# A change to a kernel

A Trainium2 kernel in raw Bass. Each change is traced through the code before it is run; then its result is given, and at the end why.

## The inputs

From the reference program:

~~~python
D_MODEL = 1024
BATCH = 1
SEQ = 1024
DEPTH = 1
D_MIX = D_MODEL
D_RWKV = D_MIX // 2
D_CONV = D_MIX - D_RWKV
HEAD_DIM = 64
N_RWKV_HEADS = D_RWKV // HEAD_DIM
N_CONV_GROUPS = D_CONV // HEAD_DIM
W_LORA = 32
A_LORA = 32
V_LORA = 32
G_LORA = 96
CONV_WIDTH = 31
FFN_CONV_WIDTH = 3
D_FF = 2816
GLU_COLS = 2 * D_CONV
RWKV_COLS = 3 * D_RWKV + W_LORA + A_LORA + G_LORA
COLS_FIRST = GLU_COLS + RWKV_COLS
COLS_REST = COLS_FIRST + V_LORA
RMS_EPS = 1e-6
LN_EPS = 1e-5
GN_EPS = 64e-5
CHUNK = 64
N_META = 16
PAD = CHUNK - N_META
A_KDIM = 128
A_HEADS = D_MODEL // A_KDIM
A_FDIM = A_HEADS * A_KDIM
A_WIDTH = D_MODEL // 2
A_VDIM = A_WIDTH // A_HEADS
POOL_WINDOWS = (2, 4, 8, 16)
B_GROUPS = 4
B_WIDTH = D_MODEL // 2
B_GDIM = B_WIDTH // B_GROUPS
N_BRANCH = 2
SPLITS = (A_FDIM, 2 * A_FDIM, 2 * A_FDIM + A_WIDTH, 2 * A_FDIM + 2 * A_WIDTH,
          2 * A_FDIM + 2 * A_WIDTH + B_WIDTH, 2 * A_FDIM + 2 * A_WIDTH + B_WIDTH + D_MODEL)
CONV_W = 3
EPS = 1e-6
def setup_inputs(seed=0):
    out = dict(first_inputs(seed))
    for name, value in second_inputs(seed + 1).items():
        if name != "x":
            out[name + "_2"] = value
    return out
def setup_inputs(seed=0):
    import zlib
    import numpy as np
    out = dict(_drawn_inputs(seed))
    spreads = {}
    factors = {'decay_up': 3.453,
     'lnx_b': 8.0,
     'cconv_b': 4.359,
     'cln_b': 8.0,
     'ffn_conv_b': 6.46,
     'meta_tokens_2': 4.113,
     'lb_logits_2': 3.359,
     'norm1_g_2': 2.817,
     'b_f_2': 8.0,
     'head_norm_g_2': 5.998,
     'conv_b_2': 64.0,
     'pool_scale_2': 2.812,
     'norm2_g_2': 8.0}
    for name, (base, spread) in spreads.items():
        noise = np.random.default_rng([zlib.crc32(name.encode()), seed]).standard_normal(out[name].shape)
        drawn = base * np.exp(spread * noise) if base else spread * noise
        out[name] = __import__('jax').numpy.asarray(drawn.astype(out[name].dtype))
    for name, factor in factors.items():
        out[name] = (out[name] * factor).astype(out[name].dtype)
    return out
~~~

## The kernel

This version passes the check below. Parts that the changes do not touch are left out, as marked.

~~~python
import itertools
from collections import namedtuple
from contextlib import ExitStack
import concourse.bass as bass
from concourse import mybir
import numpy as np
ALU = mybir.AluOpType
ACT = mybir.ActivationFunctionType
AX = mybir.AxisListType
F32 = mybir.dt.float32
F32R = mybir.dt.float32r
P = 128
T = 1024
D = 1024
KD = D // P
NT = T // P
META = 16
T2 = T + META
# ... lines 19 to 21 left out
THIRD = -(-T2 // 6) * 2
THIRDS = [(0, THIRD), (THIRD, THIRD), (2 * THIRD, T2 - 2 * THIRD)]
BY_TILES = [(0, META + 3 * P), (META + 3 * P, 3 * P), (META + 6 * P, 2 * P)]
H = 8
# ... lines 26 to 28 left out
PAIRS = H // 2
# ... lines 30 to 39 left out
def param_rows():
    pieces, first, row = [], {}, 0
    for name, rows in PARAMS:
        first[name] = row
# ... lines 44 to 50 left out
PIECES, FIRST, ROWS = param_rows()
# ... lines 52 to 71 left out
    at, first = 0, {}
    for name, a in out.items():
        first[name] = (at, a.shape[1])
        at += a.shape[1]
    return np.ascontiguousarray(np.concatenate(list(out.values()), axis=1).astype(np.float32)), first
CONSTS, CONST_AT = shape_constants()
class Made:
    def __init__(self, sem, names):
        self.sem, self.names, self.before, self.turn, self.next = sem, list(names), list(names), len(names), 0
    def order(self, names):
        self.before, self.names = self.names, list(names)
# ... lines 83 to 110 left out
LOW = 3584
WOUT_SMALL = 17920
class Scope:
# ... lines 114 to 123 left out
        first = -(-self.at // 128) * 128 if dt == F32R else -(-self.at // 32) * 32
        self.at = first + 4 * int(np.prod(shape[1:]))
        return self.nc.alloc_sbuf_tensor_at(f"{self.tag}_{name}", shape, dt, offset=first)
    def ps(self, name, shape, dt=F32):
        return self.ctx.enter_context(self.nc.psum_tensor(f"{self.tag}_{name}", shape, dt))
    def sem(self, name):
        handle = self.nc.alloc_semaphore(f"{self.tag}_{name}")
        self.used.append(handle)
        return handle
    def block(self):
        return self.ctx.enter_context(self.nc.Block())
def clear_semaphores(nc):
    nc.clear_and_free_semaphores(Scope.used)
    Scope.used = []
    nc.all_engine_barrier()
Stage = namedtuple("Stage", "sync gpsimd tensor scalar vector")
Join = namedtuple("Join", "drained x_ready lo_ready stored")
First = namedtuple("First", "first_load first_hi first_dense second_dense rest_of_second")
FirstProjection = namedtuple("FirstProjection", "first_load first_hi first_lo first_product")
Projected = namedtuple("Projected", "product_ready lo_ready psum_free tapped seeded")
Quarter0 = namedtuple("Quarter0", "load gpsimd tensor scalar vector")
Branch = namedtuple("Branch", "raw w_hi w_lo gates oa ob")
Mixed = namedtuple("Mixed", "o_lo_ready w_lo_ready product_ready gated mix_lo_ready")
EarlyWout = namedtuple("EarlyWout", "w raw w_hi w_lo hi lo sources")
FirstWout = namedtuple("FirstWout", "first_hi")
FirstUp = namedtuple("FirstUp", "first_load second_load first_hi first_lo first_dense second_dense early_hi early_lo "
# ... lines 150 to 176 left out
def first_norm(nc, ins, consts, table, ident, turned, x_src, gain, hi, lo, col_mu, col_landed, following):
    with Scope(nc, "norm1", at=TOKENS1) as s:
# ... lines 179 to 195 left out
        def sync(sp):
            def load_x(i):
                sp.dma_start(x[:, i, :], x_src[:, i, :]).then_inc(x_landed[i], 16)
            load_x(0)
            sp.dma_start(ident[:], const_of(consts, "ident")).then_inc(ident_landed, 16)
# ... lines 201 to 243 left out
        def vector(dve):
# ... lines 245 to 250 left out
            def split(i):
                dve.wait_ge(hi_ready, i + 1)
                nc.vector.tensor_tensor(lo[:, :, columns(i)], turned[i % 2][:], hi[:, :, columns(i)].bitcast(F32),
                                        ALU.subtract).then_inc(lo_ready, 1)
# ... lines 255 to 268 left out
            nc.vector.tensor_copy(table[:, 0:ROWS], row_bank.rearrange("p a b -> p (a b)")[:, 0:ROWS]).then_inc(
# ... lines 270 to 296 left out
class Stream:
    def __init__(self, s, projected, spare):
        self.raw = s.sb("w_raw", [P, KD, P])
        self.spare = spare.sb("w_raw_spare", [P, KD, P])
        self.hi = s.sb("w_hi", [P, 2, KD, P], F32R)
        self.lo = s.sb("w_lo", [P, 2, KD, P], F32R)
# ... lines 303 to 310 left out
    def load(self, sp, n, slot, src, first=False):
# ... lines 312 to 322 left out
    def split_lo(self, eng, tensor_tensor, n, slot, m=P):
        eng.wait_ge(self.hi_ready, n + 1)
        tensor_tensor(self.lo[:, slot, :, 0:m], self.raw_of(n, m),
                                self.hi[:, slot, :, 0:m], ALU.subtract).then_inc(self.lo_ready, 1)
# ... lines 327 to 334 left out
def first_projections(nc, ins, table, col_mu, col_landed, hi, lo, c, rkv, low, conv, projected, quarter0):
# ... lines 336 to 338 left out
    order = [("low", 0, 64), ("low", 1, 96)] + [("rkv", n, P) for n in (4, 5, 6, 7, 0, 1, 2, 3, 8, 9, 10, 11)]
    steps = GLU + len(order)
    between = [15, 14, 14, 6] + [6, 6, 7, 6, 6, 5, 6, 7, 6, 0, 6, 6, 5, 0]
    with Scope(nc, "proj1", at=WEIGHTS1) as s:
# ... lines 343 to 360 left out
        def first_load(sp, n):
            st.load(sp, n, n, source(n), first=True)
        def first_hi(act, n):
# ... lines 364 to 392 left out
        def scalar(act):
# ... lines 394 to 406 left out
            def seed(f):
                act.wait_ge(st.psum_free, 2 * f + 2)
                column, bias = FIRST["cconv_w"] + f, FIRST["cconv_b"] + f
                nc.scalar.activation(conv[:, f, :], c[:, f, 0:T], ACT.Identity, scale=table[:, column:column + 1],
                                     bias=table[:, bias:bias + 1]).then_inc(projected.seeded, 1)
# ... lines 412 to 467 left out
def first_taps(nc, dve, table, c, conv, projected):
    todo = iter([(f, t) for f in range(4) for t in range(min(f, 1), CONVW)])
    def taps(n):
        for f, t in itertools.islice(todo, n):
            column = FIRST["cconv_w"] + 4 * t + f
            if t == 0:
                bias = FIRST["cconv_b"] + f
                nc.vector.tensor_scalar(conv[:, f, :], c[:, f, 0:T], table[:, column:column + 1],
                                        table[:, bias:bias + 1], ALU.mult, ALU.add).then_inc(projected.tapped, 1)
# ... lines 477 to 483 left out
RAWS = 3
EARLY = 4
# ... lines 486 to 506 left out
    order = [(n, 0) for n in ADMIT] + [("lba0", 0), ("lba1", 0)]
# ... lines 508 to 523 left out
def early_wout_buffers(nc, w, hi, lo, rkv, conv):
    def at(offset, name, dt=F32R):
        return Scope(nc, "wout1", at=offset).sb(name, [P, D], dt)
    raw = [at(offset, f"raw{e}", F32) for e, offset in enumerate(WOUT1_SLOTS[2 * EARLY:])]
    places = [(WOUT1_SLOTS[2 * n], WOUT1_SLOTS[2 * n + 1]) for n in range(EARLY)]
    places += [(WOUT1_LATE[2 * n], WOUT1_LATE[2 * n + 1]) for n in range(KD - EARLY)]
    w_hi, w_lo = ([at(place[part], f"{name}{k}") for k, place in zip(WOUT1_ORDER, places)]
                  for part, name in enumerate(("w_hi", "w_lo")))
    return EarlyWout(w, raw, w_hi, w_lo, hi, lo, [t[:, f, :] for t in (rkv, conv) for f in range(4)])
def recurrence1(nc, ins, consts, table, ident, rkv, low, c, conv, projected, wout):
    place = quarter_pieces()
    CONSTS_LANDED = 16 * 8
    with Scope(nc, "rec1") as s:
# ... lines 537 to 555 left out
        slots = [WEIGHTS1 + n * KD * P * 4 for n in range(7)]
        lba, xt, lm1, xx, lm0, kk, tt = (at(slots[n]).sb(name, shape) for n, (name, shape) in enumerate((
# ... lines 558 to 608 left out
        def eight(name, q, b):
            tile, row = walked[name]
# ... lines 611 to 639 left out
        def bank(name, q):
# ... lines 641 to 649 left out
        def load(sp):
# ... lines 651 to 654 left out
            for name, tile in masks.items():
                sp.dma_start(tile[:], const_of(consts, name)).then_inc(consts_landed, 16)
            for n, name in enumerate(("before", "upto")):
                sp.dma_start(both[:, n, :], const_of(consts, name)).then_inc(consts_landed, 16)
            for name, tile in (("chunk_run", run_mask0), ("expand", expand0)):
                sp.dma_start(tile[:], const_of(consts, name)).then_inc(consts_landed, 16)
# ... lines 661 to 1240 left out
        def tensor_pieces(pe):
# ... lines 1242 to 1266 left out
            def spread(h, q):
# ... lines 1268 to 1396 left out
            def key_spread(q):
# ... lines 1398 to 1400 left out
                outs = [start_piece(f"kkx{h}", q) for h in range(2)]
# ... lines 1402 to 1586 left out
def project_and_norm(nc, tag, w, hi, lo, x, ident, gain, x_src, following, post_gain=None, x_dst=None,
# ... lines 1588 to 1591 left out
    order = WOUT1_ORDER if early else list(range(KD))
    done = EARLY if early else 0
    with Scope(nc, tag, at=WOUT1_REST if early else STAGE) as s:
        if mixed:
            w_hi, w_lo = ([Scope(nc, tag, at=at).sb(f"{n}{k}", [P, D], F32R)[:] for k, at in enumerate(places)]
                          for n, places in (("w_hi", WOUT2_HI), ("w_lo", WOUT2_LO)))
            raws = Scope(nc, tag, at=WOUT2_RAW)
            raw = [raws.sb(f"raw{e}", [P, D]) for e in range(RAWS)]
            normed = Scope(nc, tag, at=WOUT2_NORMED).sb("normed", [P, 2, D])
            s.at = WOUT2_REST
        else:
            w_hi, w_lo = ([t[order.index(k)][:] for k in range(KD)] for t in (early.w_hi, early.w_lo))
            raw = early.raw
# ... lines 1605 to 1641 left out
        def bank(n):
# ... lines 1643 to 1651 left out
        def first_hi(act):
# ... lines 1653 to 1727 left out
                    pe.wait_ge(following.summed_sem, following.summed(tile_at[summed_tile], "T2"))
# ... lines 1729 to 1864 left out
            following.token_sums(dve, 6, turned_of(tiles - 2), ("T2",))
# ... lines 1866 to 1869 left out
def feed_forward(nc, tag, ins, table, ident, hi, lo, f, second, post_gain, out_dst, x_src=None, gain=None, meta_src=None,
# ... lines 1871 to 1900 left out
    with Scope(nc, tag, at=STAGE if second else STAGE1) as s:
# ... lines 1902 to 1921 left out
        slots = [(w03[0][:, 0], w03[1][:, 0]), (w12[0][:, 0], w12[1][:, 0]), (w12[0][:, 1], w12[1][:, 1]),
# ... lines 1923 to 1929 left out
        row = T2P if second else T
# ... lines 1931 to 1964 left out
        tail = Scope(nc, tag, at=t_at + 4 * D)
# ... lines 1966 to 1970 left out
        tail = Scope(nc, tag, at=LOW)
# ... lines 1972 to 2031 left out
        def first_load(sp):
# ... lines 2033 to 2102 left out
        def plain_split_lo(pool, n):
# ... lines 2104 to 2107 left out
            w, raw = plain_operands(n)
# ... lines 2109 to 2166 left out
        def gpsimd(pool):
            tt = nc.gpsimd.tensor_tensor
# ... lines 2169 to 2256 left out
        def dense(pe, n):
            if second:
                o, first, columns = plain_pieces(0)[min(n, 2)]
                late = columns - P
                piece = (o, first, columns) if n < 2 else (o[:, 0:late], first, late) if n == 2 else (
                    o[:, late:columns], first + late, P)
            else:
                at, columns = ((0, 512), (512, 256), (768, 128), (896, 128))[n]
                piece = (out[0][:, at // 512, at % 512:at % 512 + columns], c0 + at, columns)
            return plain_product(0, [piece])
        def first_dense(pe):
# ... lines 2268 to 2270 left out
        def second_dense(pe):
# ... lines 2272 to 2274 left out
        def tensor(pe):
# ... lines 2276 to 2379 left out
            dense(pe, 3).then_inc(plain_up, 1)
# ... lines 2381 to 2419 left out
        def plain_split_hi(act, n):
# ... lines 2421 to 2424 left out
            w, raw = plain_operands(n)
            nc.scalar.activation(w[0][:], raw[:], ACT.Copy).then_inc(plain_hi, 1)
        def first_hi(act):
            plain_split_hi(act, 0)
        def scalar(act):
# ... lines 2430 to 2432 left out
            def statistics(n, src, scratch, col, sums_sem, std_sem):
                m = src.shape[0]
                activation(scratch, src, ACT.Square, accum_out=sums[0:m, col:col + 1]).then_inc(sums_sem, 1)
# ... lines 2436 to 2627 left out
        def vector(dve):
# ... lines 2629 to 2655 left out
            def split_tile(n):
                dve.wait_ge(hi_ready, n + 1)
                cols = new_columns(n)
                vec.tensor_tensor(new_lo[:, :, cols], turned[(n + 1) % 2][:, :, 0:new_rows(n)], new_hi[:, :, cols].bitcast(F32),
                                  ALU.subtract).then_inc(lo_ready, 1)
# ... lines 2661 to 2692 left out
            def plain_hidden_lo(g):
                dve.wait_ge(plain_hid_hi, g + 1)
                vec.tensor_tensor(hid_lo[:, g % 2, :], staged, hid_hi[:, g % 2, :].bitcast(F32), ALU.subtract).then_inc(
# ... lines 2696 to 2805 left out
            vec.tensor_tensor(hid20[1][:, 1, :], staged, hid20[1][:, 0, :].bitcast(F32), ALU.subtract).then_inc(
# ... lines 2807 to 2839 left out
FULL2 = T2 // P
TAIL2 = T2 - FULL2 * P
LEVELS2 = 7
UNITS = 4
# ... lines 2844 to 2860 left out
    first = 3 * len(FIRST_BLOCKS) + 3 * u + sum(s < u for s in LONGER)
    return list(range(first, first + 3 + (u in LONGER)))
def columns_of_piece(p):
    return BY_TILES[p] if p < 3 else THIRDS[p % 3]
def mixer_pieces():
    order = []
    for n in range(len(FIRST_BLOCKS)):
        order += [("dense", 3 * n + b) for b in range(3)]
        if 2 <= n < 6:
            order += [(f"mapped{b}", n - 2) for b in range(3)]
    for u in range(H * UNITS):
        dense = pieces_of_slot(u)
        spreads = [(f"spread{b}", u // 8 - 1) for b in range(3)] if u % 8 == 1 and u > 8 else []
        order += [("dense", dense[0])] + spreads[0:1]
        if u % 8 == 0:
            order += [(f"vt{b}", u // 8) for b in range(3)]
        order += [("kt", u), ("dense", dense[1])] + spreads[1:2]
        if u and u % 8 == 0:
# ... lines 2879 to 2886 stand in the diff
    w = ins["w_in_2"][0]
    place = mixer_pieces()
    slots = H * UNITS
    tail_pieces = range(pieces_of_slot(slots)[0], 3 * CHUNKS2)
    def piece(block, b):
        return 3 * BLOCKS2.index(block) + b
    with Scope(nc, "mix2", at=STAGE) as s:
        slot = Scope(nc, "mix2", at=SLOT)
        raw = slot.sb("raw", [P, KD, P])
# ... lines 2896 to 2901 left out
        w_hi = [h.sb(f"w_hi{e}", [P, KD, P], F32R) for e, h in enumerate((slot, s))]
        w_lo = [h.sb(f"w_lo{e}", [P, KD, P], F32R) for e, h in enumerate((slot, s))]
# ... lines 2904 to 2926 left out
        sums, part = (carve(1, T2)[:, 0, :] for _ in range(2))
        assert s.at <= SLOT
        sc = s.ps("sc", [P, 2, 512])
        out = s.ps("out", [P, 2, 512])
        e = s.ps("e", [P, BANKS, 512])
        upd = s.ps("upd", [P, 512])
# ... lines 2933 to 2938 left out
        pool_step, diff_ready = s.sem("pool_step"), s.sem("diff_ready")
        f_ready, total_ready, tree_ready, qa_ready, kl_ready = (
            s.sem(n) for n in ("f_ready", "total_ready", "tree_ready", "qa_ready", "kl_ready"))
        sc_ready, masked, paired, added, out_ready, upd_ready, state_ready, o_ready = (
# ... lines 2943 to 2948 stand in the diff
            return P if i < FULL2 else TAIL2
        def tiles_of(u):
            g = u % UNITS
            return [2 * g, 2 * g + 1] + ([FULL2] if g == UNITS - 1 else [])
# ... lines 2953 to 2957 left out
        def number(u, i):
            return (u // UNITS) * TILES2 + i
# ... lines 2960 to 2979 left out
        def bank(name, n):
# ... lines 2981 to 2989 left out
        def await_block_taken(eng, blk):
            for b in (1, 2):
                await_taken(eng, "dense", piece(blk, b))
        def load_raw(sp, n):
            blk = BLOCKS2[n]
            sp.dma_start(raw[:], w[:, blk * P:(blk + 1) * P].rearrange("(k p) m -> p k m", p=P)).then_inc(raw_landed, 16)
        def first_load(sp):
            load_raw(sp, 0)
        def sync(sp):
            for n in range(1, CHUNKS2):
                sp.wait_ge(lo_ready, n)
                load_raw(sp, n)
                if n == 1:
                    sp.wait_ge(join.x_ready, NT)
                    sp.dma_start(rate[:], const_of(consts, "pool_rate")).then_inc(consts_landed, 16)
                    sp.dma_start(w_pool[:], ins["w_pool_2"][0].rearrange("g c d -> c g d")).then_inc(consts_landed, 16)
                    sp.dma_start(masks[:, 1, :], const_of(consts, "eye")).then_inc(consts_landed, 16)
                    sp.dma_start(masks[:, 2:8, :].rearrange("p a b -> p (a b)"), const_of(consts, "levels")).then_inc(
                        consts_landed, 16)
                    sp.dma_start(window[:], const_of(consts, "head_window")).then_inc(consts_landed, 16)
                    sp.dma_start(expand[:], const_of(consts, "expand")).then_inc(consts_landed, 16)
# ... lines 3011 to 3014 left out
        def gpsimd(pool):
            tt = nc.gpsimd.tensor_tensor
            def weight_lo(n):
                pool.wait_ge(hi_ready, n + 1)
                tt(w_lo[n % 2][:], raw[:], w_hi[n % 2][:], ALU.subtract).then_inc(lo_ready, 1)
            def decay_totals(u):
                for l in range(TOTALS):
# ... lines 3022 to 3026 left out
                    tt(total(u, l + 1), whole[:, :, 0], whole[:, :, 1], ALU.mult).then_inc(total_ready, 1)
# ... lines 3028 to 3035 left out
            for u in range(slots):
                if u + 1 < slots:
                    decay_totals(u + 1)
                for p in pieces_of_slot(u):
                    weight_lo_by(p)
# ... lines 3041 to 3047 stand in the diff
                await_piece(act, "dense", 3 * (n - 2) + 2)
                await_piece(act, "dense", 3 * (n - 2) + 1)
            nc.scalar.activation(w_hi[n % 2][:], raw[:], ACT.Copy).then_inc(hi_ready, 1)
        def first_hi(act):
            weight_hi(act, 0)
        def scalar(act):
            activation = nc.scalar.activation
            def evacuate(p):
                blk, (c, m) = BLOCKS2[p // 3], columns_of_piece(p)
                await_piece(act, "dense", p)
                src = bank("dense", p)[:, 0:m]
                if blk >= GS:
# ... lines 3060 to 3062 left out
                    activation(ev[:, store % 2, 0:m], src, ACT.Copy).then_inc(taken("dense", p), 1)
                    await_taken(act, "dense", p)
                    act.dma_start(proj[:, blk - GS, c:c + m], ev[:, store % 2, 0:m]).then_inc(stored[store % 2], 16)
                else:
# ... lines 3067 to 3077 left out
                    elif blk >= FS:
# ... lines 3079 to 3082 left out
                        if h >= 3 and h % 2:
                            await_piece(act, "sum", h // 2 - 1)
# ... lines 3085 to 3091 left out
                    activation(dst[:, c:c + m], src, ACT.Copy).then_inc(taken("dense", p), 1)
# ... lines 3093 to 3100 left out
            def activate_gate(j):
                await_block_taken(act, OS + j)
                activation(oa[:, j, :], oa[:, j, :], ACT.Silu).then_inc(og_active, 1)
# ... lines 3104 to 3114 left out
            def keys_turned(u):
# ... lines 3116 to 3118 left out
                activation(kt[:, u % 2], bank("kt", u)[:, 0:2 * P].rearrange("p (i b) -> p i b", b=P), ACT.Copy).then_inc(
# ... lines 3120 to 3127 left out
            def result(u):
# ... lines 3129 to 3132 left out
                act.wait_ge(out_ready, number(u, tiles_of(u)[-1]) + 1)
                activation(o[hp, (u // 8) % 2, cols_of(u)], out[hp, u % 2, 0:width(u)], ACT.Copy).then_inc(o_ready, 1)
            def squares(j):
                act.wait_ge(o_ready, 8 * (j + 1))
# ... lines 3137 to 3139 left out
            def deviation(j):
                await_piece(act, "sum", j)
# ... lines 3142 to 3146 left out
                last.then_inc(taken("sum", j), 1)
            def branch_weight():
                act.wait_ge(branch_landed, 32)
                activation(branch.w_hi[0][:], branch.raw[0][:], ACT.Copy).then_inc(branch_w_ready, 1)
            def split_ob(k):
                activation(branch.ob[0][:, k, :], ob[:, k, :], ACT.Copy).then_inc(ob_hi_ready, 1)
# ... lines 3153 to 3163 left out
            for u in range(slots):
                dense = pieces_of_slot(u)
# ... lines 3166 to 3173 left out
                evacuate(dense[1])
# ... lines 3175 to 3179 left out
                for p in dense[2:]:
                    evacuate(p)
            evacuate(tail_pieces[0])
            evacuate(tail_pieces[1])
            result(slots - 1)
            squares(PAIRS - 1)
            evacuate(tail_pieces[2])
# ... lines 3187 to 3195 stand in the diff
            for b in range(2):
                act.wait_ge(stored[b], 16 * 24)
        def vector(dve):
            vec = nc.vector
# ... lines 3200 to 3204 left out
            def windows(g):
# ... lines 3206 to 3209 left out
                src, dst, other = p, sums, part
# ... lines 3211 to 3219 left out
                vec.scalar_tensor_tensor(diff[:, g % 2, :], src, 1.0 / 2 ** (g + 1), p, ALU.mult,
                                         ALU.subtract).then_inc(diff_ready, 1)
# ... lines 3222 to 3252 left out
            def whole_tiles(u):
# ... lines 3254 to 3264 left out
                if u >= 3:
                    dve.wait_ge(out_ready, number(u - 3, tiles_of(u - 3)[-1]) + 1)
# ... lines 3267 to 3272 left out
            def mask(u, i):
# ... lines 3274 to 3280 left out
                vec.tensor_tensor(mk[g % 2][0:n, 1 + at.start:1 + at.stop, 0:m], src[:, at, 0:m], masks[0:n, at, 0:m],
                                  ALU.mult).then_inc(masked, 1)
                dve.wait_ge(masked, g + 1)
# ... lines 3284 to 3308 left out
            def inverse(j):
                await_taken(dve, "sum", j)
                if j:
                    for b in (1, 2):
                        await_piece(dve, f"spread{b}", j - 1)
                vec.reciprocal(inv[:], std[:]).then_inc(inv_ready, 1)
            def finish(j, b):
                hg = table[:, FIRST["head_norm_g_2"] + j:FIRST["head_norm_g_2"] + j + 1]
                dve.wait_ge(og_active, j + 1)
                cs = slice(3 * b * GROUP, min(3 * (b + 1) * GROUP, T2))
                await_piece(dve, f"spread{b}", j)
                vec.scalar_tensor_tensor(o[:, j % 2, cs], bank(f"spread{b}", j)[:, 0:cs.stop - cs.start], hg, o[:, j % 2, cs],
                                         ALU.mult, ALU.mult).then_inc(taken(f"spread{b}", j), 1)
                await_taken(dve, f"spread{b}", j)
                last = vec.tensor_tensor(oa[:, j, cs], o[:, j % 2, cs], oa[:, j, cs], ALU.mult)
                if b == 2:
# ... lines 3325 to 3331 stand in the diff
            vec.memset(std[:], 1.0)
            vec.memset(masks[0:C1, 0, :], 1.0)
            vec.memset(masks[C1:P, 0, :], 0.0)
            dve.wait_ge(prepared, 2)
            for i in range(2):
                vec.tensor_tensor(lower[:, 1 + i, :], logits[:, i, :], lower[:, 0, :], ALU.subtract).then_inc(prepared, 1)
# ... lines 3338 to 3389 left out
                    whole_tiles(u + 1)
                if u and u % 8 == 0:
                    inverse(u // 8 - 1)
            mask(slots - 1, FULL2)
            state(slots - 1, FULL2 - 1)
# ... lines 3395 to 3404 stand in the diff
                pe.wait_ge(e_free[b], c - 1)
            return e[:, b, :]
        def end_piece(last, name, n):
            last.then_inc(e_ready[place[name, n][0]], 1)
        def dense_piece(pe, p, ks=range(KD)):
            n, (c, m) = p // 3, columns_of_piece(p)
            if ks[0] == 0:
                pe.wait_ge(lo_ready, n + 1)
                start_piece(pe, "dense", p)
            dst = e[:, place["dense", p][0], :]
            for kd in ks:
                for part_, (a, b) in enumerate(((w_hi, hi), (w_hi, lo), (w_lo, hi))):
                    last = nc.tensor.matmul(dst[:, 0:m], a[n % 2][:, kd, :], b[:, kd, c:c + m],
                                            start=kd == 0 and part_ == 0, stop=kd == KD - 1 and part_ == 2)
            if ks[-1] == KD - 1:
                end_piece(last, "dense", p)
        def first_dense(pe):
            dense_piece(pe, 0)
        def second_dense(pe):
            dense_piece(pe, 1, range(KD // 2))
        def rest_of_second(pe):
            dense_piece(pe, 1, range(KD // 2, KD))
        def tensor(pe):
            mm = nc.tensor.matmul
            def dense(p):
                dense_piece(pe, p)
# ... lines 3431 to 3452 left out
            def scores(u, i):
                g, n = number(u, i), size(i)
                pe.wait_ge(tree_ready, tree(u, TREE - 1))
                if g >= 2:
                    pe.wait_ge(masked, g - 1)
# ... lines 3458 to 3473 left out
            def outputs(u, i):
# ... lines 3475 to 3478 left out
                if first:
                    if u >= 2:
                        pe.wait_ge(o_ready, u - 1)
# ... lines 3482 to 3488 left out
                if i == FULL2:
                    pe.wait_ge(state_ready, h * FULL2 + i)
# ... lines 3491 to 3521 left out
            def spread(j, b):
# ... lines 3523 to 3539 left out
            for u in range(slots):
                pieces, tiles, earlier = pieces_of_slot(u), tiles_of(u), before(u)
# ... lines 3542 to 3561 left out
                if u == slots - 1:
                    outputs(u, tiles[0])
                if spreading:
                    spread(u // 8 - 1, 2)
                dense(pieces[2])
                for i in tiles[2:]:
                    scores(u, i)
                for p in pieces[3:]:
                    dense(p)
            dense(tail_pieces[0])
            outputs(slots - 1, FULL2 - 1)
            dense(tail_pieces[1])
            outputs(slots - 1, FULL2)
# ... lines 3575 to 3585 stand in the diff
    raw = [at(a, f"raw{e}", [P, KD, P]) for e, a in enumerate((108544, 182528))]
    w_hi = [at(a, f"w_hi{e}", [P, KD, P], F32R) for e, a in enumerate((112640, 186624))]
    w_lo = [at(a, f"w_lo{e}", [P, KD, P], F32R) for e, a in enumerate((178432, 190720))]
    gates = at(MIXED, "gates", [P, 2, 2, T2])
    oa = [at(86528, "oahi", [P, 4, T2], F32R), at(116736, "oalo", [P, 4, T2], F32R)]
    ob = [at(145152, "obhi", [P, 4, T2], F32R), at(161792, "oblo", [P, 4, T2], F32R)]
    return Branch(raw, w_hi, w_lo, gates, oa, ob)
def branches(nc, ins, buffers, proj, oa_full, mix_hi, mix_lo, s):
    w = [ins["w_branch_a_2"][0], ins["w_branch_b_2"][0]]
    raw, w_hi, w_lo, gates, oa, ob = buffers
    w_landed = [s.sem(f"w_landed{e}") for e in range(2)]
    gates_landed = [s.sem(f"gates_landed{e}") for e in range(2)]
    gates_active = s.sem("gates_active")
    o_hi_ready, o_lo_ready, w_hi_ready, w_lo_ready = (
        s.sem(n) for n in ("o_hi_ready", "o_lo_ready", "w_hi_ready", "w_lo_ready"))
# ... lines 3601 to 3607 stand in the diff
        def weight(n):
            if n >= 3:
                sp.wait_ge(w_lo_ready, n - 2)
            for b in range(2):
                sp.dma_start(raw[n % 2][:, 4 * b:4 * b + 4, :], w[b][:, n * P:(n + 1) * P].rearrange(
                    "(k p) m -> p k m", p=P)).then_inc(w_landed[n % 2], 16)
        for n in range(KD):
# ... lines 3615 to 3619 left out
            for b in range(2):
                sp.dma_start(gates[:, e, b, :], proj[:, n + 8 * b, :]).then_inc(gates_landed[e], 16)
    def gpsimd(pool):
        for n in range(1, KD):
            e = n % 2
            pool.wait_ge(w_hi_ready, n)
            nc.gpsimd.tensor_tensor(w_lo[e][:], raw[e][:], w_hi[e][:], ALU.subtract).then_inc(w_lo_ready, 1)
    def tensor(pe):
        for n in range(KD):
# ... lines 3629 to 3644 stand in the diff
            act.wait_ge(w_landed[n % 2], 32 * ((n + 1) // 2))
            if n >= 2:
                act.wait_ge(product_ready, 2 * (n - 1))
            nc.scalar.activation(w_hi[n % 2][:], raw[n % 2][:], ACT.Copy).then_inc(w_hi_ready, 1)
        def gate(n):
            act.wait_ge(gates_landed[n % 2], 32 * (n // 2 + 1))
            nc.scalar.activation(gates[:, n % 2], gates[:, n % 2], ACT.Sigmoid).then_inc(gates_active, 1)
        for hi, _, full in split:
# ... lines 3653 to 3655 left out
        for n in range(KD):
# ... lines 3657 to 3660 left out
            else:
                following.first_hi(act)
            act.wait_ge(mixed, n + 1)
            nc.scalar.activation(mix_hi[:, n, :], gates[:, n % 2, 0, :], ACT.Copy).then_inc(mix_hi_ready, 1)
    def vector(dve):
        vec = nc.vector
        for n, (hi, lo, full) in enumerate(split):
            dve.wait_ge(o_hi_ready, n + 1)
            vec.tensor_tensor(lo, full, hi.bitcast(F32), ALU.subtract).then_inc(o_lo_ready, 1)
        for n in range(KD):
            e = n % 2
            dve.wait_ge(gates_active, n + 1)
            for i, b in enumerate((1, 0)):
                g = gates[:, e, b, :]
                dve.wait_ge(product_ready, 2 * n + i + 1)
                g2 = g[:, 0:2 * THIRD].rearrange("p (a b) -> p a b", a=2)
                vec.tensor_tensor(g2, out[i][:, 0:2, 0:THIRD], g2, ALU.mult)
                vec.tensor_tensor(g[:, 2 * THIRD:], out[i][:, 2, 0:T2 - 2 * THIRD], g[:, 2 * THIRD:],
                                  ALU.mult).then_inc(gated, 1)
            dve.wait_ge(gated, 2 * n + 2)
            vec.tensor_tensor(gates[:, e, 0, :], gates[:, e, 0, :], gates[:, e, 1, :], ALU.add).then_inc(mixed, 1)
            dve.wait_ge(mix_hi_ready, n + 1)
            vec.tensor_tensor(mix_lo[:, n, :], gates[:, e, 0, :], mix_hi[:, n, :].bitcast(F32),
                              ALU.subtract).then_inc(mix_lo_ready, 1)
    def stage(following):
        return Stage(sync, gpsimd, tensor, lambda act: scalar(act, following), vector)
    return stage, Mixed(o_lo_ready, w_lo_ready, product_ready, gated, mix_lo_ready)
SCRATCH = [("proj2", (P, CHUNKS2 - GS, T2)), ("x_mid", (P, NT, D)), ("x3", (P, NT, D)), ]
def program(nc, ins, consts, out, scratch):
    x_src = ins["x"].rearrange("b (i p) d -> p (b i) d", p=P)
    Scope.used = []
    with Scope(nc, "top") as s:
        ident = s.sb("ident", [P, P])
        table = s.sb("table", [P, ROWS])
        x = Scope(nc, "tokens", at=TOKENS).sb("x", [P, NT, D])
        blk1, blk2 = Scope(nc, "blk1", at=FEATURES), Scope(nc, "blk2", at=FEATURES)
        first = [blk1.sb(n, [P, KD, T], F32R) for n in ("hi", "lo")]
        second = [blk2.sb(n, [P, KD, T2P], F32R)[:, :, 0:T2] for n in ("hi", "lo")]
        with Scope(nc, "mixed1", side="right") as r:
            wout, first_sum = first_mixer(nc, ins, consts, table, ident, x_src, r, first)
            clear_semaphores(nc)
            branch = branch_buffers(nc)
            oa = middle(nc, ins, consts, table, ident, x, x_src, wout, first_sum, first, second, branch, scratch)
        clear_semaphores(nc)
        ending(nc, ins, table, ident, x, branch, oa, second, scratch, out)
def first_mixer(nc, ins, consts, table, ident, x_src, r, first):
    rkv = r.sb("rkv", [P, 12, T])
    with Scope(nc, "mix1", at=FEATURES) as m:
        col_mu = m.sb("col_mu", [P, 2])
        low = m.sb("low", [P, 2, T])
        col_landed = m.sem("col_landed")
        projected = Projected(*(m.sem(n) for n in Projected._fields))
        with Scope(nc, "in1", at=CONV_IN) as g:
            c = g.sb("c", [P, 4, CONVW - 1 + T])
            hi = g.sb("hi", [P, KD, T], F32R)
            lo = g.sb("lo", [P, KD, T], F32R)
            conv = r.sb("conv", [P, 4, T])
            wout = early_wout_buffers(nc, ins["w_out"][0], first[0], first[1], rkv, conv)
            recurrence, quarter0, first_sum = recurrence1(nc, ins, consts, table, ident, rkv, low, c, conv, projected, wout)
            turned = [g.ps(f"turned{e}", [P, KD, P]) for e in range(2)]
            projections, beginning = first_projections(nc, ins, table, col_mu, col_landed, hi, lo, c, rkv, low, conv,
                                                       projected, quarter0)
            norm = first_norm(nc, ins, consts, table, ident, turned, x_src, ins["norm_pre_mix"], hi, lo, col_mu, col_landed,
                              beginning)
            run(nc, "first", norm, projections, recurrence)
    return wout, first_sum
def middle(nc, ins, consts, table, ident, x, x_src, wout, first_sum, first, second, branch, scratch):
    hi1, lo1 = first
    hi, lo = second
    proj, x_mid = scratch["proj2"], scratch["x_mid"]
    kept = Scope(nc, "mixed2", at=MIXED)
    ob = kept.sb("ob", [P, 4, T2])
    oa = kept.sb("oa", [P, 4, T2])
    with Scope(nc, "join") as j:
        join = Join(*(j.sem(n) for n in Join._fields))
        mixer, first_block = mixer2(nc, ins, consts, table, ident, hi, lo, proj, oa, ob, join, branch)
        ffn, first_up = feed_forward(nc, "ffn1", ins, table, ident, hi1, lo1, x, False, ins["norm_post_ffn"], scratch["x3"],
                                     x_src=x_mid, gain=ins["norm1_g_2"], meta_src=ins["meta_tokens_2"], new_hi=hi,
                                     new_lo=lo, join=join, following=first_block)
        project, _ = project_and_norm(nc, "wout1", ins["w_out"][0], hi1, lo1, x, ident, ins["norm_pre_ffn"], x_src, first_up,
                                      post_gain=ins["norm_post_mix"], x_dst=x_mid, early=wout, first_sum=first_sum)
        run(nc, "middle", project, ffn, mixer)
    return oa
def ending(nc, ins, table, ident, x, buffers, oa, second, scratch, out):
    hi, lo = second
    with Scope(nc, "branch") as b:
        branch, mixed = branches(nc, ins, buffers, scratch["proj2"], oa, hi, lo, b)
        ffn, first_up = feed_forward(nc, "ffn2", ins, table, ident, hi, lo, x, True,
                                     ins["final_norm_g_2"].rearrange("(a d) -> a d", a=1), out)
        wout, first_wout = project_and_norm(nc, "wout2", ins["w_out_2"][0], hi, lo, x, ident, ins["norm2_g_2"],
                                            scratch["x3"], first_up, meta_src=ins["meta_tokens_2"], mixed=mixed)
        run(nc, "ending", branch(first_wout), wout, ffn)
def kernel(**inputs):
    import concourse.bacc as bacc
    from concourse.bass_utils import run_bass_kernel_spmd
    nc = bacc.Bacc("TRN2", target_bir_lowering=False, num_devices=1, dynamic_dma_scratch_size=1024)
    arrays, ins = {}, {}
    for name, a in inputs.items():
# ... lines 3759 to 3761 left out
        ins[name] = nc.dram_tensor(name, a.shape, F32, kind="ExternalInput").ap()
    arrays["shape_constants"] = CONSTS
    consts = nc.dram_tensor("shape_constants", CONSTS.shape, F32, kind="ExternalInput").ap()
    out_t = nc.dram_tensor("out", (1, T, D), F32, kind="ExternalOutput").ap()
    out = out_t.rearrange("b (i p) d -> p (b i) d", p=P)
    scratch = {n: nc.dram_tensor(n, sh, F32).ap() for n, sh in SCRATCH}
# ... lines 3768 to 3770 left out
~~~

## The check

Each version is built for the chip and then run in the instruction-level simulator with its race detector on. The run must end, and the outputs must be finite and agree with the reference within bounds. A version can fail by a data race, a semaphore race, a deadlock, NaN or inf, wrong values, a read of memory that it has not written, or a refusal by the build. The simulator fills memory that was never written with NaN and refuses most reads of bytes that still belong to an earlier tile. The race detector takes semaphore waits and drains, with what follows from them, as order. Queue order serves between TensorE's matmuls and transposes, except in the row-tile case below; on another engine it does not order a compute instruction's write after an earlier compute instruction's read, whatever the distance. It also counts as data races, when nothing orders them, two engines on one PSUM bank and 32-partition quadrant, reads included; two matmuls from different row tiles of one tiling mode into one bank and quadrant; and two Pool instructions in which different Q7 cores both read or both write the same 16 partitions, the cores being counted from each operand's start partition. A wait on an engine's compute instruction covers its earlier compute instructions. Most reads of SBUF or PSUM bytes last written under another tensor's name are refused, padding included.

## Change 1, to the kernel above

~~~diff
--- before.py
+++ after.py
@@ -2879,8 +2879,8 @@
             order.append(("sum", u // 8 - 1))
         order += spreads[2:3] + [("dense", p) for p in dense[2:]]
     tail = list(range(pieces_of_slot(H * UNITS)[0], 3 * CHUNKS2))
-    order += [("dense", p) for p in tail[:4]] + [("sum", PAIRS - 1)] + [("dense", p) for p in tail[4:]]
-    order += [(f"spread{b}", PAIRS - 1) for b in range(3)]
+    order += [("dense", p) for p in tail[:4]] + [("sum", PAIRS - 1)] + [("dense", p) for p in tail[4:-1]]
+    order += [(f"spread{b}", PAIRS - 1) for b in range(3)] + [("dense", tail[-1])]
     assert sum(name == "dense" for name, _ in order) == 3 * CHUNKS2 and sorted(BLOCKS2) == list(range(CHUNKS2))
     return {key: (n % BANKS, n // BANKS + 1) for n, key in enumerate(order)}
 def mixer2(nc, ins, consts, table, ident, hi, lo, proj, oa, ob, join, branch):
@@ -2943,6 +2943,7 @@
             s.sem(n) for n in ("sc_ready", "masked", "paired", "added", "out_ready", "upd_ready", "state_ready", "o_ready"))
         squared, inv_ready, scaled, finished = (s.sem(n) for n in ("squared", "inv_ready", "scaled", "finished"))
         branch_landed, branch_w_ready, ob_hi_ready = (s.sem(n) for n in ("branch_landed", "branch_w_ready", "ob_hi_ready"))
+        branch_lo_ready, ob_lo_ready = s.sem("branch_lo_ready"), s.sem("ob_lo_ready")
         def summed_at(m):
             return (row_set(1), m - 3) if 3 <= m < 6 else (row_set(0), m if m < 3 else m - 3)
         def size(i):
@@ -3041,7 +3042,7 @@
             for p in tail_pieces:
                 weight_lo_by(p)
             pool.wait_ge(branch_w_ready, 1)
-            tt(branch.w_lo[0][:], branch.raw[0][:], branch.w_hi[0][:], ALU.subtract)
+            tt(branch.w_lo[0][:], branch.raw[0][:], branch.w_hi[0][:], ALU.subtract).then_inc(branch_lo_ready, 1)
         def weight_hi(act, n):
             act.wait_ge(raw_landed, 16 * (n + 1))
             if n >= 2:
@@ -3187,9 +3188,9 @@
             split_ob(0)
             split_ob(1)
             evacuate(tail_pieces[3])
+            split_ob(2)
             deviation(PAIRS - 1)
             branch_weight()
-            split_ob(2)
             split_ob(3)
             for p in tail_pieces[4:]:
                 evacuate(p)
@@ -3325,7 +3326,8 @@
                     last.then_inc(finished, 1)
             def split_ob(k):
                 dve.wait_ge(ob_hi_ready, k + 1)
-                vec.tensor_tensor(branch.ob[1][:, k, :], ob[:, k, :], branch.ob[0][:, k, :].bitcast(F32), ALU.subtract)
+                vec.tensor_tensor(branch.ob[1][:, k, :], ob[:, k, :], branch.ob[0][:, k, :].bitcast(F32),
+                                  ALU.subtract).then_inc(ob_lo_ready, 1)
             logits = table[:, FIRST["lb_logits_2"]:FIRST["lb_logits_2"] + 16].rearrange("p (r c) -> p r c", r=2)
             vec.tensor_tensor(lower[:, 0, :], logits[:, 0, :], logits[:, 1, :], ALU.max).then_inc(prepared, 1)
             vec.memset(eps[:], RMS_EPS).then_inc(prepared, 1)
@@ -3395,10 +3397,10 @@
             for row in range(2):
                 split_ob(row)
             inverse(PAIRS - 1)
-            for row in range(2, 4):
-                split_ob(row)
+            split_ob(2)
             for b in range(3):
                 finish(PAIRS - 1, b)
+            split_ob(3)
         def start_piece(pe, name, n):
             b, c = place[name, n]
             if c > 1:
@@ -3575,11 +3577,26 @@
             dense(tail_pieces[2])
             dense(tail_pieces[3])
             sums_of(PAIRS - 1)
-            for p in tail_pieces[4:]:
+            for p in tail_pieces[4:-1]:
                 dense(p)
             for b in range(3):
                 spread(PAIRS - 1, b)
+            dense(tail_pieces[-1])
+            pe.wait_ge(masked, number(slots - 1, FULL2) + 1)
+            pe.wait_ge(o_ready, slots)
+            pe.wait_ge(branch_lo_ready, 1)
+            for kd in range(EARLY_ROWS):
+                pe.wait_ge(ob_lo_ready, kd + 1)
+                branch_rows(pe, branch, (sc[:, 0, :], sc[:, 1, :], out[:, 0, :]), 0, 1, kd)
     return Stage(sync, gpsimd, tensor, scalar, vector), First(first_load, first_hi, first_dense, second_dense, rest_of_second)
+EARLY_ROWS = 2
+def branch_rows(pe, branch, outs, e, b, k):
+    x_hi, x_lo = branch.ob if b else branch.oa
+    for part, (w, x) in enumerate(((branch.w_hi, x_hi), (branch.w_hi, x_lo), (branch.w_lo, x_hi))):
+        for o, (c, m) in zip(outs, THIRDS):
+            mm = pe.matmul(o[:, 0:m], w[e][:, 4 * b + k, :], x[:, k, c:c + m], start=k == 0 and part == 0,
+                           stop=k == 3 and part == 2)
+    return mm
 def branch_buffers(nc):
     def at(offset, name, shape, dt=F32):
         return Scope(nc, "branch", at=offset).sb(name, shape, dt)
@@ -3601,7 +3618,6 @@
     product_ready, gated, mixed, mix_hi_ready, mix_lo_ready = (
         s.sem(n) for n in ("product_ready", "gated", "mixed", "mix_hi_ready", "mix_lo_ready"))
     split = [(oa[0][:, k, :], oa[1][:, k, :], oa_full[:, k, :]) for k in range(4)]
-    pieces = [(c, m, bank) for bank, (c, m) in enumerate(THIRDS)]
     with Scope(nc, "branch") as banks:
         out = [banks.ps(f"out{e}", [P, 3, 512]) for e in range(2)]
     def sync(sp):
@@ -3629,16 +3645,13 @@
             e = n % 2
             if n:
                 pe.wait_ge(w_lo_ready, n)
-            for i, (b, hi, lo) in enumerate(((1, *ob), (0, *oa))):
+            for i, b in enumerate((1, 0)):
                 if n:
                     pe.wait_ge(gated, 2 * (n - 1) + i + 1)
-                for k in range(4):
+                for k in range(0 if n or i else EARLY_ROWS, 4):
                     if n == 0 and i:
                         pe.wait_ge(o_lo_ready, k + 1)
-                    for part, (x, y) in enumerate(((w_hi, hi), (w_hi, lo), (w_lo, hi))):
-                        for c, m, bank in pieces:
-                            mm = nc.tensor.matmul(out[i][:, bank, 0:m], x[e][:, 4 * b + k, :], y[:, k, c:c + m],
-                                                  start=k == 0 and part == 0, stop=k == 3 and part == 2)
+                    mm = branch_rows(pe, buffers, [out[i][:, bank, :] for bank in range(3)], e, b, k)
                 mm.then_inc(product_ready, 1)
     def scalar(act, following):
         def weight_hi(n):
~~~

### Trace

1. The hunks in order.
   - `mixer_pieces`: the last dense piece moves behind the last three spreads. This touches the `e` banks and `e_free` counts.
   - New semaphores `branch_lo_ready` and `ob_lo_ready`.
   - Pool: the `branch.w_lo[0]` subtraction increments `branch_lo_ready`.
   - ScalarE: `split_ob(2)` moves before `deviation(PAIRS - 1)` and `branch_weight()`.
   - DVE: `split_ob` increments `ob_lo_ready`; row 3 moves behind the three `finish` calls.
   - TensorE: the last dense piece follows the spreads, then two early rows go into `sc[:, 0]`, `sc[:, 1]`, `out[:, 0]`; new `EARLY_ROWS` and `branch_rows`.
   - `branches`: `pieces` goes, and the first product starts at k = 2.

2. Piece order. TensorE now issues `tail_pieces[4:-1]`, three spreads, then `tail_pieces[-1]`, the order of the new `order` list. The printed `sc` and `out` take two banks each and `upd` one; eight in all leaves `BANKS` at most 3. With 3, the last dense piece takes the bank of spread0 and waits until spread0 is taken.

3. Does that close a cycle? Spread0 is released by DVE's `finish(PAIRS - 1, 0)`. DVE reaches it through `split_ob(0)`, `split_ob(1)`, `inverse`, `split_ob(2)`. `inverse` needs "sum" taken, which ScalarE does in `deviation`; `split_ob(2)` needs the third `ob_hi_ready`, which ScalarE gives before `deviation`. ScalarE needs TensorE's `sums_of` there, issued before any of the moved pieces. Example with six tail pieces: t0..t3, sum, t4, s0, s1, s2, t5. s0 needs t3 taken, s1 needs sum taken, s2 needs t4 taken, t5 needs s0 taken. ScalarE's evacuation of t5 is its last piece and DVE awaits nothing from it. No cycle appears.

4. Semaphore counts on the bank. Can the DVE and ScalarE increments of one `e_free` meet a wait in either order? Each next piece in a bank starts only after the previous one is taken, so increments are serialised. `await_taken` of spread0 waits for its own count, and the next increment cannot make that wait pass sooner. The new semaphores each have a single incrementing engine.

5. ScalarE move. `split_ob(2)` writes `branch.ob[0]` row 2: `obhi` starts at 145152, a row is 1040 * 4 = 4160 bytes, so 153472 to 157632. It no longer follows the wait on "sum". Does a mixer buffer that `sums_of` reads lie there? The layout lines are left out, so no overlap can be shown. `evacuate(tail_pieces[3])` still precedes it, awaiting t3, which covers all earlier TensorE work except `sums_of`. The source `ob` is read in the same way as for rows 0 and 1 just before. The question stays open, with no fault shown.

6. DVE move. Row 3 waits on `ob_hi_ready >= 4`, which ScalarE gives after `branch_weight()`, before evacuating `tail_pieces[4:]`. ScalarE does not wait on DVE there. `ob_lo_ready` reaches 2 after rows 0 and 1, in order, so `kd + 1` names the right rows. The remaining low rows are needed only after the stage ends.

7. Early operands. The weights `w_hi[0]` come from ScalarE; TensorE waits on `branch_lo_ready >= 1`, and Pool reached that after `branch_w_ready >= 1`, so both parts are ordered. The ob high rows are ordered through DVE's `ob_hi_ready` wait. All are written under the tensors in `Branch`, the same names that are read. Indices: b = 1, k = 0 and 1 give weight rows 4 and 5 of 8. `THIRD` = 174 * 2 = 348, so the pieces are 348, 348, 344 columns, at most 512 in a 2 KiB bank, as the Trainium skill's PSUM page requires of one matmul. F32R operands and fp32 output are as in the removed loop. `pe.matmul` uses the engine handle, just as `act.dma_start` and `sp.dma_start` do.

8. PSUM reuse before the early rows. Last reader of `sc`: `mask(31, 8)`. `number(31, 8)` = 7 * TILES2 + 8; with 9 tiles that is 71, so the wait is `masked >= 72`, the last mask increment. That also covers both `sc` slots, the older mask included. `out[:, 0]` holds even slots; the last reader is `result(30)`, and `o_ready >= 32` covers result 31 too. Earlier row-tile matmuls into these banks finished before their readers, so no cross-row-tile overlap remains.

9. Does the next stage continue in the same banks? In the mixer `sc`, `out`, `e`, `upd` are consecutive allocations that fill the eight banks, so `sc` is banks 0 and 1, and `out[:, 0]` is bank 2. `branches` allocates `out0` as three banks first in its own scope, after the mixer's scope has closed: banks 0, 1, 2. Piece order matches `zip(outs, THIRDS)`: columns 0, 348, 696. The first product has i = 0, b = 1 and `out[0]`, the target of the early rows.

10. Accumulation. Early: start at k = 0, part 0, which clears the whole bank's bits for all four quadrants, one group per bank. Later: k = 2, 3 with start false, stop at k = 3, part 2. The Trainium skill's PSUM page says bits persist across executes, and only TensorE changes them, so the sums add. Nothing printed writes banks 0 to 2 between the two parts; the early rows end the mixer's TensorE program. For n = 0, i = 1 the range is 0..3 with a fresh start in `out1`; for n = 7 both ranges are 0..3. `mm` is returned as the last matmul, so `product_ready` keeps its meaning.

11. Names. The first half is written as `mix2_sc` and `mix2_out`, the second as `branch_out0`. Is an accumulating matmul a read under a foreign name? DVE's read takes exactly the columns 0:348, 0:348, 0:344 that the later matmuls last wrote under `branch_out0`, so the explicit read is clean. The accumulation itself goes by written bits, and the page does not call it a tensor read. This remains the uncertain access.

12. Stage boundary. `clear_semaphores` and an all-engine barrier stand between middle and ending, so the absence of waits for ob rows in `branches` is covered by the stage end.

13. Weighing: no cycle, miscounted wait or wrong index follows from the printed lines. The riskiest new access is the k = 2 accumulation in `out0` onto banks begun under other names; matching bank order and persistent written bits close it numerically. Less certain are the name rule for accumulation and the unseen layout under ob row 2. The forecast is a pass, with G the main alternative.

Verdict before the run: it passes the check (chance of passing: 70 in 100).

### Result

The version read memory that it had not written, or went out of bounds.

~~~text
RuntimeError: Attempt to read data for psum tensor branch_out0 (id: 21) accessed memory that's potentially conflicting with
  - mix2_sc (line 128, 
~~~

## Trying a fix

Step 11 names the fault: the k = 2 accumulation reads `branch_out0` over partial sums last written as `mix2_sc`; the message is cut after "line 128". The same slip sits in `mix2_out`. One handle must serve both halves, so `branch_buffers`, already shared by both stages, allocates it.

~~~diff
--- before.py
+++ after.py
@@ -143,5 +143,5 @@
 Projected = namedtuple("Projected", "product_ready lo_ready psum_free tapped seeded")
 Quarter0 = namedtuple("Quarter0", "load gpsimd tensor scalar vector")
-Branch = namedtuple("Branch", "raw w_hi w_lo gates oa ob")
+Branch = namedtuple("Branch", "raw w_hi w_lo gates oa ob out")
 Mixed = namedtuple("Mixed", "o_lo_ready w_lo_ready product_ready gated mix_lo_ready")
 EarlyWout = namedtuple("EarlyWout", "w raw w_hi w_lo hi lo sources")
@@ -3588,5 +3588,5 @@
             for kd in range(EARLY_ROWS):
                 pe.wait_ge(ob_lo_ready, kd + 1)
-                branch_rows(pe, branch, (sc[:, 0, :], sc[:, 1, :], out[:, 0, :]), 0, 1, kd)
+                branch_rows(pe, branch, [branch.out[0][:, bank, :] for bank in range(3)], 0, 1, kd)
     return Stage(sync, gpsimd, tensor, scalar, vector), First(first_load, first_hi, first_dense, second_dense, rest_of_second)
 EARLY_ROWS = 2
@@ -3607,8 +3607,10 @@
     oa = [at(86528, "oahi", [P, 4, T2], F32R), at(116736, "oalo", [P, 4, T2], F32R)]
     ob = [at(145152, "obhi", [P, 4, T2], F32R), at(161792, "oblo", [P, 4, T2], F32R)]
-    return Branch(raw, w_hi, w_lo, gates, oa, ob)
+    with Scope(nc, "branch") as banks:
+        out = [banks.ps(f"out{e}", [P, 3, 512]) for e in range(2)]
+    return Branch(raw, w_hi, w_lo, gates, oa, ob, out)
 def branches(nc, ins, buffers, proj, oa_full, mix_hi, mix_lo, s):
     w = [ins["w_branch_a_2"][0], ins["w_branch_b_2"][0]]
-    raw, w_hi, w_lo, gates, oa, ob = buffers
+    raw, w_hi, w_lo, gates, oa, ob, out = buffers
     w_landed = [s.sem(f"w_landed{e}") for e in range(2)]
     gates_landed = [s.sem(f"gates_landed{e}") for e in range(2)]
@@ -3619,6 +3621,4 @@
         s.sem(n) for n in ("product_ready", "gated", "mixed", "mix_hi_ready", "mix_lo_ready"))
     split = [(oa[0][:, k, :], oa[1][:, k, :], oa_full[:, k, :]) for k in range(4)]
-    with Scope(nc, "branch") as banks:
-        out = [banks.ps(f"out{e}", [P, 3, 512]) for e in range(2)]
     def sync(sp):
         def weight(n):
~~~

Every write, accumulation and DVE read of the first product now names `branch_out0`. `branch_buffers` runs after the first mixer's scopes close, so the pair likely takes banks 0 to 5 and closes its scope before the mixer allocates its eight. The waits on `masked` and `o_ready` still free banks 0 to 2. The risks are a different bank base and a hidden overlap under ob row 2; a pass is likelier. Chance of passing: 83 in 100.

The patched version passed the check.

The run confirms that one name for both halves satisfies the check; the patched version was not run on a chip. If `out0` already lay on those banks in order, the matmuls are unchanged and only the check is quieted. The printed part of the message names neither the instruction nor `mix2_out`; that the read is the k = 2 accumulation, and that `mix2_out` is touched as well, is inferred from the code. No wait is added or removed. The early rows now need `branch_out0` to lie where their waits protect. Step 11 raised the accumulation but did not settle it. Banks 0 to 5 stay a guess.

## Why change 1 failed

The check refuses most reads of bytes last written under another tensor's name, and adding to a partial sum reads it. Before the change each group began in `branches` at k = 0, overwriting.

On a chip only the checker objects, if `out0` falls on those three banks in order. The Trainium skill's PSUM page says that the bits belong to physical PSUM and persist.

The trace in hindsight. Step 11 went wrong. It asked the right question, whether an accumulating matmul is "a read under a foreign name", and answered it with "The accumulation itself goes by written bits, and the page does not call it a tensor read". It had cleared only the later DVE read, and it left the accumulation as "the uncertain access".

That answer was assumed. The printed check, which refuses most such reads, names no exemption for a matmul that adds to a partial sum. The Trainium skill's PSUM page says that a matmul without `first_mm` adds to the destination where the bit is set, so the old bytes enter the result.

Step 9 inferred that `out0` lands on `sc` and `out[:, 0]`; the printed part of the message confirms only an overlap with `mix2_sc`. With step 10, that bears on the chip's arithmetic, not on the name rule. Step 13 kept G as the main alternative but ranked it below a pass. The pass of the patched version, which changes the tensor that the early rows write and leaves every wait in place, fits the deadlock and count reasoning of steps 3, 4 and 8, including `number(31, 8)` = 71.

To carry over. When an accumulation group is continued or read through another handle, check that each matmul that adds to it, and each read of it, names the PSUM tensor under which those bytes were last written. Matching banks are not enough for a checker that refuses most reads under another name.
